# A change to a kernel

A Trainium2 kernel in raw Bass. Each change is traced through the code before it is run; then its result is given, and at the end why.

## The inputs

From the reference program:

~~~python
D_MODEL = 1024
BATCH = 1
SEQ = 256
DEPTH = 2
N_MIXERS = 2
N_RWKV_LAYERS = (DEPTH + 1) // 2
N_GMLP_LAYERS = DEPTH // 2
N_MEM = 256
RWKV_HEAD = 64
RWKV_HEADS = D_MODEL // RWKV_HEAD
LORA_DECAY = 64
LORA_AAA = 64
LORA_GATE = 160
GN_EPS = 64e-5
GMLP_CHUNK = 128
GMLP_WIDTH = 2 * D_MODEL
GMLP_GROUP_DIM = 128
GMLP_GROUPS = GMLP_WIDTH // GMLP_GROUP_DIM
XATTN_HEADS = 4
XATTN_HEAD_DIM = D_MODEL // XATTN_HEADS
D_FF = 2816
RMS_EPS = 1e-6
N_A_LAYERS = DEPTH // 2
N_B_LAYERS = DEPTH - N_A_LAYERS
A_HEADS = 8
A_KEY_DIM = 128
A_VAL_DIM = D_MODEL // A_HEADS
A_FORGET_DIM = A_HEADS * A_KEY_DIM
A_VAL_WIDTH = A_HEADS * A_VAL_DIM
A_IN_WIDTH = 2 * A_FORGET_DIM + 2 * A_VAL_WIDTH
A_CHUNK = 64
B_WINDOWS = (128, 512, 2048)
B_DILATIONS = (1, 4, 16)
B_GROUPS = 3
B_HEADS = 16
B_HEAD_DIM = D_MODEL // B_HEADS
B_QKV_WIDTH = B_GROUPS * B_HEADS * B_HEAD_DIM
B_BLOCK = 128
NUM_BUCKETS = 32
MAX_DISTANCE = 2048
EPS = 1e-6
_drawn_inputs = setup_inputs
def setup_inputs(seed=0):
    out = dict(first_inputs(seed))
    for name, value in second_inputs(seed + 1).items():
        if name != "x":
            out[name + "_2"] = value
    return out
def setup_inputs(seed=0):
    import zlib
    import numpy as np
    out = dict(_drawn_inputs(seed))
    spreads = {}
    factors = {'mem_norm': 4.624,
     'xattn_norm': 7.285,
     'rwkv_w1': 3.633,
     'rwkv_w2': 3.595,
     'rwkv_k_k': 2.846,
     'rwkv_ln_b': 6.795,
     'gmlp_v_norm': 5.664,
     'k_gain_2': 4.108,
     'b_q_gain_2': 3.857}
    for name, (base, spread) in spreads.items():
        noise = np.random.default_rng([zlib.crc32(name.encode()), seed]).standard_normal(out[name].shape)
        drawn = base * np.exp(spread * noise) if base else spread * noise
        out[name] = __import__('jax').numpy.asarray(drawn.astype(out[name].dtype))
    for name, factor in factors.items():
        out[name] = (out[name] * factor).astype(out[name].dtype)
    return out
~~~

## The kernel

This version passes the check below. Parts that the changes do not touch are left out, as marked.

~~~python
from contextlib import ExitStack
import math
import numpy as np
import concourse.bass as bass
from concourse import mybir
F32 = mybir.dt.float32
F32R = mybir.dt.float32r
I32 = mybir.dt.int32
ALU = mybir.AluOpType
ACT = mybir.ActivationFunctionType
AX = mybir.AxisListType
P = 128
T = 256
D = 1024
NC = D // P
F = 2816
FC = F // P
RING = 4
WIDE = FC // 2
# ... lines 20 to 28 left out
    def wait(self, eng, label):
        eng.wait_ge(self.sem, self.counts.get(label, 1))
class Stage:
    def __init__(self, name, tiles, per_tile, width):
        self.name, self.tiles, self.per_tile, self.width = name, tiles, per_tile, width
        self.slabs = tiles * per_tile
        self.iters = self.slabs // RING
        assert self.slabs % RING == 0
def pack_columns(names_and_widths):
    at, out = 0, {}
    for name, width in names_and_widths:
# ... lines 40 to 50 left out
COL, N_COLS = pack_columns(VECTORS)
# ... lines 52 to 54 left out
GROUPS = 3
# ... lines 56 to 93 left out
def plan(blocks):
    st = []
# ... lines 96 to 121 left out
    base, row = 0, {8: 0, WIDE: 0}
    for s in out:
        s.base, s.row = base, row[s.width]
# ... lines 125 to 131 left out
GAIN_OF = {"ffn0": "ffn1_norm0", "rwkv": "mix_norm0", "xattn0": "xattn_norm0", "ffn1": "ffn2_norm0",
# ... lines 133 to 135 left out
UNSPLIT = ("final_norm", "mix_norm0")
def run(eng, stage, body, between=None):
# ... lines 138 to 153 left out
class Resources:
    def __init__(self, nc, ctx, io, counts):
# ... lines 156 to 161 left out
        self.hi = sb("hi", [P, RING, WIDE * P], F32R)
        self.lo = sb("lo", [P, RING, WIDE * P], F32R)
# ... lines 164 to 172 left out
        self.base = -(-nc.sbuf_base // 64) * 64
# ... lines 174 to 190 left out
        self.bank = [ctx.enter_context(nc.psum_tensor(f"bank{b}", [P, 512], F32)) for b in range(8)]
# ... lines 192 to 194 left out
        self.lo_ready = sem("lo_ready")
        self.slab_used = sem("slab_used")
        self.banks_freed = sem("banks_freed")
# ... lines 198 to 215 left out
        self.act_done = Steps(sem("mixer_activations"), counts.setdefault("mixer_activations", {}))
        self.dve_done = Steps(sem("mixer_vectors"), counts.setdefault("mixer_vectors", {}))
        self.pool_done = Steps(sem("mixer_pool"), counts.setdefault("mixer_pool", {}))
        self.loads_before = 0
    def at(self, name, offset, shape, dt=F32):
# ... lines 221 to 226 left out
    def v1(self, name, c):
# ... lines 228 to 230 left out
class Shared:
# ... lines 232 to 238 left out
    def act_hi(self, act, s, q, width, turn):
        k, w = self.k, width * P
        if not width:
            return
        act.wait_ge(k.landed[q], 16 * (turn + 1))
        if not (isinstance(s, int) and s < RING):
            act.wait_ge(k.slab_used, s - (RING - 1))
        act.activation(k.hi[:, q, :w], k.raw[:, q, :w], ACT.Copy).then_inc(k.hi_ready, 1)
    def dve_lo(self, dve, s, q, width):
        k = self.k
        if not width:
            return
        w = width * P
        dve.wait_ge(k.hi_ready, s + 1)
        dve.tensor_tensor(k.lo[:, q, :w], k.raw[:, q, :w], k.hi[:, q, :w].bitcast(F32),
                          ALU.subtract).then_inc(k.lo_ready, 1)
    def sp_stage(self, sp, st):
        k = self.k
        src, w = (k.io["w8"], 8 * P) if st.width == 8 else (k.io["w11"], WIDE * P)
        def body(i, _):
            for q in range(RING):
                s = st.base + RING * i + q
                if not (isinstance(s, int) and s < RING):
                    sp.wait_ge(k.lo_ready, s - (RING - 1))
                sp.dma_start(k.raw[:, q, :w], src[bass.ds(st.row + RING * i + q, 1), :, :].rearrange(
                    "a p w -> p (a w)")).then_inc(k.landed[q], 16)
        first = 1 if st.base == 0 else 0
# ... lines 266 to 275 left out
    def pe_slab(self, pe, s, bank, moving, ready=None, chunks=range(NC), first=True, whole=True, spare=3):
        k, q = self.k, s % RING
        pe.wait_ge(k.lo_ready, s + 1)
        pe.wait_ge(k.banks_freed, RING + s + 1 - spare)
        out = bank[:, :T]
        for kc in chunks:
            if ready:
                ready(kc)
            xh, xl = moving(kc)
            wh, wl = (w[:, q, kc * P:(kc + 1) * P] for w in (k.hi, k.lo))
            last = kc == NC - 1
            pe.matmul(out, wh, xh, start=first and kc == 0, stop=False)
            pe.matmul(out, wh, xl, start=False, stop=False)
            mm = pe.matmul(out, wl, xh, start=False, stop=last)
        if whole:
            mm.then_inc(k.slab_used, 1)
    def keys_hi(self, act, c):
        k = self.k
        act.activation(k.Kh[:, c, :], k.X[:, c, :], ACT.Copy, scale=k.v1("kv_norm", c)).then_inc(k.kv_hi, 1)
    def keys_lo(self, dve, c):
        k = self.k
        dve.wait_ge(k.kv_hi, c + 1)
        dve.scalar_tensor_tensor(k.Kl[:, c, :], k.X[:, c, :], k.v1("kv_norm", c), k.Kh[:, c, :].bitcast(F32),
                                 ALU.mult, ALU.subtract).then_inc(k.kv_lo, 1)
    def act_stage(self, act, st, follow=None, between=None):
        k = self.k
        def body(i, ahead):
            for q in range(RING):
                if follow:
# ... lines 305 to 311 stand in the diff
                if chunks.start and middle:
                    middle()
                for q in range(2):
                    s, last = st.base + q, chunks.stop == st.width
                    if not last:
                        pe.wait_ge(k.lo_ready, s + 1)
                        pe.wait_ge(k.banks_freed, s + 1)
                    for kc in chunks:
                        ready(0, kc)
                        xh, xl = moving(0, kc)
                        wh, wl = (w[:, q, kc * P:(kc + 1) * P] for w in (k.hi, k.lo))
                        pe.matmul(k.bank[q][:, :T], wh, xh, start=kc == 0, stop=False)
                        pe.matmul(k.bank[q][:, :T], wh, xl, start=False, stop=False)
                        mm = pe.matmul(k.bank[q][:, :T], wl, xh, start=False, stop=last)
                    if last:
                        mm.then_inc(k.slab_used, 1)
        def body(i, skip=0):
            for q in range(skip, RING):
                s, kg = st.base + RING * i + q, q % st.per_tile
                pe.wait_ge(k.lo_ready, s + 1)
                if kg == 0:
                    pe.wait_ge(k.banks_freed, s + 1)
                out = k.bank[q - kg][:, :T]
                for kc in range(st.width):
                    if q < st.per_tile:
                        ready(kg, kc)
                    xh, xl = moving(kg, kc)
                    wh, wl = (w[:, q, kc * P:(kc + 1) * P] for w in (k.hi, k.lo))
                    first, last = kg == kc == 0, kg == st.per_tile - 1 and kc == st.width - 1
                    pe.matmul(out, wh, xh, start=first, stop=False)
# ... lines 342 to 352 stand in the diff
        elif after_first:
            first_pair(None if late else after_first)
            body(0, 2)
            if late:
                after_first()
            with pe.Fori(1, st.iters) as i:
                body(i)
        else:
            with pe.Fori(0, st.iters) as i:
                body(i)
    def pe_first_stage(self, pe, st, late=False):
        self.split_n["pe"] += NC
        self.pe_stage_h(pe, st, lambda: self.norm(pe, "pe"), late)
    def pe_stage_h(self, pe, st, after_first=None, late=False, rest=False):
        k, n = self.k, self.split_n["pe"] - NC
        self.pe_stage(pe, st, lambda kg, kc: (k.Hh[:, kc, :], k.Hl[:, kc, :]),
                      lambda kg, kc: pe.wait_ge(k.h_lo, n + kc + 1), after_first=after_first, late=late, rest=rest)
    def dve_project(self, dve, st, dest, scaled=True, before=None, between=None):
        k = self.k
        if scaled:
            dve.wait_ge(k.rstd_ready, self.norm_n["dve"])
        def body(i, ahead):
            for q in range(RING):
                s = st.base + RING * i + q
                dve.wait_ge(k.slab_used, s + 1)
                if before:
                    before(i, q)
                if scaled:
                    ins = dve.tensor_tensor(dest(i, q), k.bank[q][:, :T], k.R[:], ALU.mult)
                else:
                    ins = dve.tensor_copy(dest(i, q), k.bank[q][:, :T])
                ins.then_inc(k.banks_freed, 1)
                self.dve_lo(dve, s + RING, q, ahead)
        run(dve, st, body, between)
    def prep(self, eng, e, src, gain, c, split=True, square=True, wait=None):
        k = self.k
        ns, nq = self.split_n[e] + c, self.square_n[e] + c
        if e == "act":
            if wait:
                wait(c)
            if split:
                eng.activation(k.Hh[:, c, :], src[:, c, :], ACT.Copy, scale=k.v1(gain, c)).then_inc(k.h_hi, 1)
# ... lines 395 to 413 left out
    def prep_all(self, eng, e, src, gain, split=True, square=True, wait=None):
        for c in range(NC):
            self.prep(eng, e, src, gain, c, split, square, wait)
        self.prepped(e, split, square)
    def prepped(self, e, split=True, square=True):
        self.split_n[e] += NC * split
        self.square_n[e] += NC * square
    def act_resid(self, act, st, gain, keys=False):
        k, split = self.k, gain not in UNSPLIT
        for c in range(NC):
# ... lines 424 to 426 left out
            if gain:
                self.prep(act, "act", k.X, gain, c, split,
                          wait=lambda _: act.wait_ge(k.banks_freed, RING + s + st.per_tile))
# ... lines 430 to 437 left out
    def dve_resid(self, dve, st, coef, gain, keys=False):
        k, split = self.k, gain not in UNSPLIT
        late = st.per_tile == 1
        def prepare(c):
            dve.wait_ge(k.banks_freed, RING + st.base + (c + 1) * st.per_tile)
            self.prep(dve, "dve", k.X, gain, c, split)
        for c in range(NC):
            s = st.base + c * st.per_tile
            dve.wait_ge(k.slab_used, s + st.per_tile)
            dve.scalar_tensor_tensor(k.X[:, c, :], k.bank[s % RING][:, :T], coef, k.X[:, c, :],
                                     ALU.mult, ALU.add).then_inc(k.banks_freed, st.per_tile)
# ... lines 449 to 486 left out
class FeedForward:
    def __init__(self, sh, name, order, nxt, keys_next=False, keys_now=False):
        self.sh, self.k, self.n, self.next_gain = sh, sh.k, order, nxt
        self.keys_next, self.keys_now = keys_next, keys_now
        self.st_in, self.st_out = sh.stage[f"ffn_in{name[3]}"], sh.stage[f"ffn_out{name[3]}"]
    def pe(self, pe):
        sh, k = self.sh, self.k
        sh.pe_first_stage(pe, self.st_in, late=self.n == 0)
        done = 2 + FC * self.n
        sh.pe_stage(pe, self.st_out,
                    lambda kg, kc: (k.Ah[:, kg * WIDE + kc, :], k.Al[:, kg * WIDE + kc, :]),
                    lambda kg, kc: pe.wait_ge(k.al_ready, done + WIDE * kg + kc + 1))
    def act(self, act):
        sh, k, st = self.sh, self.k, self.st_in
# ... lines 501 to 503 left out
        def body(i, ahead):
            for j in range(2):
                m, s = 2 * i + j, st.base + RING * i + 2 * j
                g = FC * self.n + m
                turn = st.base // RING + i + 1
                act.wait_ge(k.gate_scaled, g + 1)
                act.wait_ge(k.a_ready, g + 1)
                act.activation(k.sgate[:, j, :], k.gate[:, j, :], ACT.Silu).then_inc(k.silu_done, 1)
                sh.act_hi(act, s + RING, 2 * j, ahead, turn)
                sh.act_hi(act, s + 1 + RING, 2 * j + 1, ahead, turn)
                act.wait_ge(k.a_ready, g + 3)
                act.activation(k.Ah[:, bass.ds(m, 1), :].rearrange("p a t -> p (a t)"), k.act32[:, j, :],
                               ACT.Copy).then_inc(k.ah_ready, 1)
        run(act, st, body)
        sh.act_resid(act, self.st_out, self.next_gain, self.keys_next)
    def dve(self, dve):
        sh, k, st = self.sh, self.k, self.st_in
# ... lines 521 to 525 left out
        def body(i, ahead):
            for j in range(2):
                m, s = 2 * i + j, st.base + RING * i + 2 * j
                g = FC * self.n + m
                dve.wait_ge(k.slab_used, s + 1)
                dve.wait_ge(k.silu_done, g + 1)
                dve.tensor_tensor(k.gate[:, j, :], k.bank[2 * j][:, :T], k.R[:], ALU.mult).then_inc(k.gate_scaled, 1)
                sh.dve_lo(dve, s + RING, 2 * j, ahead)
                dve.wait_ge(k.slab_used, s + 2)
                dve.wait_ge(k.a_ready, g + 1)
                dve.tensor_tensor(k.up[:, j, :], k.bank[2 * j + 1][:, :T], k.R[:], ALU.mult).then_inc(k.banks_freed, 2)
                dve.wait_ge(k.silu_done, g + 3)
                dve.wait_ge(k.banks_freed, RING + s + 2)
                dve.wait_ge(k.al_ready, g + 1)
                dve.tensor_tensor(k.act32[:, j, :], k.sgate[:, j, :], k.up[:, j, :], ALU.mult).then_inc(k.a_ready, 1)
                sh.dve_lo(dve, s + 1 + RING, 2 * j + 1, ahead)
                dve.wait_ge(k.ah_ready, g + 1)
                dve.wait_ge(k.a_ready, g + 3)
                dve.tensor_tensor(k.Al[:, bass.ds(m, 1), :].rearrange("p a t -> p (a t)"), k.act32[:, j, :],
                                  k.Ah[:, bass.ds(m, 1), :].rearrange("p a t -> p (a t)").bitcast(F32),
                                  ALU.subtract).then_inc(k.al_ready, 1)
        run(dve, st, body)
        sh.dve_resid(dve, self.st_out, 0.5, self.next_gain, self.keys_next)
class Memory:
    def __init__(self, sh):
        self.sh, self.k, self.st = sh, sh.k, sh.stage["mem_kv"]
# ... lines 552 to 554 left out
    def pe_half(self, pe, i):
        sh, k, n = self.sh, self.k, self.sh.split_n["pe"]
        s, half = i // 2, i % 2
        sh.pe_slab(pe, self.st.base + s, k.bank[s], lambda kc: (k.Hh[:, kc, :], k.Hl[:, kc, :]),
                   (lambda kc: pe.wait_ge(k.h_lo, n + kc + 1)) if s == 0 else None, chunks=range(4 * half, 4 * half + 4),
                   first=half == 0, whole=half == 1, spare=RING)
    def pe_rest(self, pe):
        sh = self.sh
        sh.split_n["pe"] += NC
        sh.pe_stage_h(pe, self.st, rest=True)
    def pe_values(self, pe):
        k = self.k
        for b in range(4):
            pe.wait_ge(k.banks_freed, RING + self.st.base + NC + 2 * b + 2)
            for j in range(4):
                c, half = 2 * b + j // 2, j % 2
                ins = pe.transpose(k.bank[4 + b][:, j * P:(j + 1) * P], self.VT[:, c, half * P:(half + 1) * P], k.ident)
            k.pe_done.done(ins, f"mem.vt{b}")
# ... lines 573 to 580 left out
        st = self.st
        self.sh.act_hi(act, st.base + s + RING, s % RING, st.width if s + RING < st.slabs else st.ahead, (st.base + s) // RING + 1)
    def dve_slab(self, dve, s):
        sh, k, st = self.sh, self.k, self.st
        at, q = st.base + s, s % RING
# ... lines 586 to 588 left out
        dve.wait_ge(k.slab_used, at + 1)
        dve.tensor_tensor(out, k.bank[q][:, :T], k.R[:], ALU.mult).then_inc(k.banks_freed, 1)
# ... lines 591 to 598 left out
class CrossAttention:
    HEADS, DH = 4, 256
    def __init__(self, sh, name, nxt):
        self.sh, self.k, self.name, self.next_gain = sh, sh.k, name, nxt
# ... lines 603 to 610 left out
        self.st = k.at(n + "st", a + 32 * KB, [P, 4, 4, 2])
    def pe(self, pe):
        sh, k, n = self.sh, self.k, self.name
        sh.pe_first_stage(pe, self.sq)
        def scores(h):
            pe.wait_ge(k.banks_freed, RING + self.sq.base + 2 * h + 2)
            if h == 0:
                pe.wait_ge(k.rstd_ready, sh.norm_n["pe"])
                k.act_done.wait(pe, "mem.v3")
# ... lines 620 to 656 left out
        sh, k, n = self.sh, self.k, self.name
# ... lines 658 to 681 left out
        sh, k, n = self.sh, self.k, self.name
# ... lines 683 to 709 left out
class GatedMlp:
    G = 16
    def __init__(self, sh, name, nxt):
        self.sh, self.k, self.next_gain = sh, sh.k, nxt
# ... lines 714 to 716 left out
        self.U, self.V = self.UV[:, :self.G, :], self.UV[:, self.G:, :]
# ... lines 718 to 731 left out
        sh, k, G = self.sh, self.k, self.G
# ... lines 733 to 763 left out
        sh, k, st = self.sh, self.k, self.uv
# ... lines 765 to 788 left out
    def dve(self, dve):
        sh, k, st = self.sh, self.k, self.uv
# ... lines 791 to 802 left out
        for b in range(8):
            k.pe_done.wait(dve, f"g.sv{b}")
            ps = k.bank[4 + b % 4][:].rearrange("p (g c t) -> p g c t", g=2, c=2)
            bs = self.BS[:, 2 * b:2 * b + 2, :].unsqueeze(2).broadcast_to([P, 2, 2, P])
# ... lines 807 to 820 left out
        self.sh, self.k, self.next_gain = sh, sh.k, nxt
# ... lines 822 to 836 left out
class Hgrn2:
    H = 8
    def __init__(self, sh, name, nxt):
        self.sh, self.k, self.next_gain = sh, sh.k, nxt
# ... lines 841 to 843 left out
        self.Q, self.CUM, self.K, self.V, self.G = (big(n, a + 8 * KB * j) for j, n in enumerate(("Q", "CUM", "K", "V", "G")))
# ... lines 845 to 853 left out
    def pe(self, pe):
        sh, k, H = self.sh, self.k, self.H
# ... lines 856 to 893 left out
        for b in range(4):
# ... lines 895 to 902 left out
            for j in range(2):
                h = 2 * b + j
                v0, v1 = self.VT[:, 0, h * P:(h + 1) * P], self.VT[:, 1, h * P:(h + 1) * P]
# ... lines 906 to 924 left out
    def act(self, act):
        sh, k, H = self.sh, self.k, self.H
# ... lines 927 to 931 left out
        def project(x, dst=None):
            st = sh.stage[f"hgrn_{x}"]
            def silu(i, q):
                act.wait_ge(k.banks_freed, RING + st.base + RING * i + q + 1)
                a = dst[:, bass.ds(RING * i + q, 1), :].rearrange("p a t -> p (a t)")
                act.activation(a, a, ACT.Silu).then_inc(k.proj_act, 1)
            sh.act_stage(act, st, silu if dst else None)
# ... lines 939 to 978 left out
    def dve(self, dve):
        sh, k, H, C = self.sh, self.k, self.H, self.C
# ... lines 981 to 994 left out
        def project(x, dst):
            sh.dve_project(dve, sh.stage[f"hgrn_{x}"],
                           lambda i, q: dst[:, bass.ds(RING * i + q, 1), :].rearrange("p a t -> p (a t)"))
# ... lines 998 to 1086 left out
class Dilated:
    ORDER = tuple((x, g) for x in "kqv" for g in range(GROUPS))
    def __init__(self, sh, name, nxt):
        self.sh, self.k, self.next_gain = sh, sh.k, nxt
        k, a = sh.k, sh.k.A0
        nc = k.nc
        self.base = sh.stage["dil_k0"].base
        self.so = sh.stage["dil_o"]
        self.K = [k.at(f"dK{z}", a + 3 * z * KB, [P, GROUPS, T]) for z in range(2)]
# ... lines 1096 to 1103 left out
        self.st = k.at("dst", a + 37 * KB, [P, 4, 2, 2])
# ... lines 1105 to 1124 left out
        sh, k = self.sh, self.k
# ... lines 1126 to 1130 left out
    def pe(self, pe):
        sh, k = self.sh, self.k
# ... lines 1133 to 1165 left out
        moving = lambda kc: (self.Oh[:, kc, :], self.Ol[:, kc, :])
        ready = lambda kc: k.dve_done.wait(pe, f"d.ol{kc}")
# ... lines 1168 to 1170 left out
        sh.pe_slab(pe, s, k.bank[0], moving, ready, chunks=range(last - 1), whole=False)
# ... lines 1172 to 1199 left out
    def pe_values(self, pe, c):
        k = self.k
        k.dve_done.wait(pe, f"d.v{c}")
        k.act_done.wait(pe, f"d.rq{c}")
        if c:
            k.dve_done.wait(pe, f"d.o{2 * c - 1}")
        if c >= 2:
            k.dve_done.wait(pe, f"d.ol{c - 2}")
        for half in range(2):
            for g in range(GROUPS):
                j = GROUPS * half + g
                out = k.bank[7][:, j * P:(j + 1) * P] if j < 4 else k.bank[3][:, (j - 4) * P:(j - 3) * P]
                ins = pe.transpose(out, self.VF[:, g, half * P:(half + 1) * P], k.ident)
        k.pe_done.done(ins, f"d.vt{c}")
# ... lines 1214 to 1250 left out
        for half in range(2):
# ... lines 1252 to 1257 left out
    def pe_heads(self, pe, c):
# ... lines 1259 to 1261 left out
        if c == NC - 1:
            k.dve_done.wait(pe, f"d.ol{c - 1}")
        for half in range(2):
# ... lines 1265 to 1267 left out
        sh, k = self.sh, self.k
# ... lines 1269 to 1340 left out
        k.act_done.done(act.activation(r, r, ACT.Exp, scale=-0.5), f"d.rq{c}")
    def act_values(self, act, c):
        k = self.k
        k.pe_done.wait(act, f"d.vt{c}")
        flat = self.VT[:].rearrange("p h g f -> p (h g f)")
# ... lines 1346 to 1350 left out
        for half in range(2):
# ... lines 1352 to 1368 left out
    def dve(self, dve):
        sh, k = self.sh, self.k
        d = lambda ins, label: k.dve_done.done(ins, label)
        kg, qg = (k.vec[:, COL[n]:COL[n] + GROUPS] for n in ("k_gain", "q_gain"))
        d(dve.scalar_tensor_tensor(self.GG[:], kg, HEAD ** -0.5, qg, ALU.mult, ALU.mult), "d.gg")
        for c in range(NC):
            z = c % 2
            for i, (x, g) in enumerate(self.ORDER):
# ... lines 1377 to 1379 left out
                dve.wait_ge(k.slab_used, s + 1)
# ... lines 1381 to 1387 left out
                ins.then_inc(k.banks_freed, 1)
                if g == GROUPS - 1:
                    dve.wait_ge(k.banks_freed, RING + s + 1)
# ... lines 1391 to 1433 left out
        for half in range(2):
# ... lines 1435 to 1444 left out
        for half in range(2):
# ... lines 1446 to 1453 left out
class Rwkv7:
# ... lines 1455 to 1457 left out
        self.sh, self.k, self.next_gain = sh, sh.k, nxt
        k = sh.k
        self.st = {x: sh.stage[f"rwkv_{x}"] for x in "rkvo"}
# ... lines 1461 to 1463 left out
        self.split = {"r": (big("Sah", 16, F32R), big("Sal", 24, F32R)), "v": (big("Sbh", 32, F32R), big("Sbl", 40, F32R))}
# ... lines 1465 to 1467 left out
        self.R, self.K, self.V, self.SIG, self.A, self.G = (big(n, kb) for n, kb in
            (("R", 72), ("K", 80), ("V", 48), ("SIG", 88), ("A", 96), ("G", 56)))
# ... lines 1470 to 1506 left out
    def pe(self, pe):
        sh, k, st = self.sh, self.k, self.st
        sh.norm(pe, "pe")
# ... lines 1510 to 1516 stand in the diff
        k.dve_done.wait(pe, "r.xw1")
# ... lines 1518 to 1524 left out
        for x, bank, cols in (("g", 7, slice(0, 128)), ("h", 4, slice(128, 160))):
# ... lines 1526 to 1543 left out
        for pair in range(4):
            n = 8 + pair
            k.act_done.wait(pe, f"r.l2{n - 4}")
            for j in range(2):
                out, f = k.bank[4 + pair][:, j * T:(j + 1) * T], slice((2 * pair + j) * P, (2 * pair + j + 1) * P)
# ... lines 1549 to 1561 stand in the diff
        sh.memory.pe_values(pe)
        sh.pe_stage(pe, st["o"], lambda kg, kc: (self.Oh[:, kc, :], self.Ol[:, kc, :]),
                    lambda kg, kc: k.dve_done.wait(pe, f"r.ol{kc}"))
    def pe_round(self, pe, n):
        steps = {}
        if 0 <= n < NC:
            steps.update(self.pe_invert(pe, n))
        if 0 <= n - 1 < NC:
            steps.update(self.pe_after(pe, n - 1))
# ... lines 1571 to 1585 stand in the diff
            if i == 0:
                k.dve_done.wait(pe, f"r.ct5{c}")
            if i == 4:
                k.act_done.wait(pe, f"r.x1{c}")
# ... lines 1590 to 1592 left out
            if i == 5:
                k.dve_done.wait(pe, f"r.gt{c}")
# ... lines 1595 to 1602 left out
    def pe_key_norm(self, pe, p):
        k = self.k
        k.act_done.wait(pe, f"r.sq{p}")
        if p >= 2:
            k.dve_done.wait(pe, f"r.g2a{p - 2}")
        elif p:
            k.dve_done.wait(pe, "r.max0")
        else:
            k.act_done.wait(pe, "r.l211")
        k.pe_done.done(pe.matmul(k.bank[7][:, :T], k.head_ones, self.SQ[:], start=True, stop=True), f"r.rb{p}")
    def pe_finish(self, pe, o):
        k = self.k
        def mean():
            k.act_done.wait(pe, f"r.y{o}")
            k.dve_done.wait(pe, f"r.ys{o}")
            if o + 2 < NC:
                k.dve_done.wait(pe, f"r.g1b{o + 2}")
# ... lines 1620 to 1622 left out
        def bs():
            k.dve_done.wait(pe, f"r.bp{o}")
            if o + 2 < NC:
                k.act_done.wait(pe, f"r.t1{o + 2}")
            k.pe_done.done(pe.matmul(k.bank[5][:, :T], k.head_ones, self.BP[:], start=True, stop=True), f"r.bs{o}")
        def var():
            k.act_done.wait(pe, f"r.ysq{o}")
            k.dve_done.wait(pe, f"r.ht{o}")
            k.pe_done.done(pe.matmul(k.bank[6][:, :T], k.head_ones, self.YSQ[:], start=True, stop=True), f"r.var{o}")
        return {"mean": mean, "bs": bs, "var": var}
    def pe_before(self, pe, c):
        k, z, AR = self.k, c % 2, self.ar(c)
        def l():
            if c >= 2:
                k.act_done.wait(pe, f"r.x1{c - 2}")
                k.act_done.wait(pe, f"r.y{c - 2}")
            else:
# ... lines 1640 to 1645 stand in the diff
                    ins = pe.matmul(k.bank[(2, 7)[e]][self.rows(i), hf * CHUNK:(hf + 1) * CHUNK], AR[f, hf, 0, i * CHUNK:(i + 1) * CHUNK],
                                    self.bk(c, 0)[f, at:at + CHUNK], start=True, stop=True, skip_group_check=True)
            k.pe_done.done(ins, f"r.l{c}")
        def gram(kind, banks, label):
            for hf in range(2):
                for e in range(2):
                    f = self.rows(e)
                    ins = pe.matmul(k.bank[banks[e]][:, hf * T:(hf + 1) * T], self.bk(c, kind)[f, hf * P:(hf + 1) * P],
                                    AR[f, hf, :, :].rearrange("p k t -> p (k t)"), start=True, stop=True)
# ... lines 1655 to 1661 stand in the diff
                k.dve_done.wait(pe, f"r.gt{c - 2}")
            elif c:
                k.dve_done.wait(pe, "r.g1b0")
            gram(0, (3, 4), f"r.g1{c}")
        def t1():
            if c >= 2:
# ... lines 1668 to 1673 stand in the diff
            k.pe_done.done(ins, f"r.t1{c}")
        def t2():
            if c >= 2:
# ... lines 1677 to 1682 stand in the diff
                    ins = pe.transpose(k.bank[6][:, o:o + P], self.bk(c, kind)[:, hf * P:(hf + 1) * P], k.ident)
            k.pe_done.done(ins, f"r.t2{c}")
        def g2():
            k.dve_done.wait(pe, f"r.l{c}")
            gram(1, (7, 2), f"r.g2{c}")
        return {"l": l, "g1": g1, "t1": t1, "t2": t2, "g2": g2}
# ... lines 1689 to 1695 left out
    def pe_invert(self, pe, c):
        k, z = self.k, c % 2
        D, DT, LN = self.D[z], self.DT[z], self.LN[z]
        steps = {}
        for lv in range(1, self.LEVELS + 1):
            a, b = self.level_banks(c, lv)
            def tiles(out, left, right):
                for u in range(4):
                    for i in range(2):
                        ins = pe.matmul(out[self.rows(i), u * 32:(u + 1) * 32], left(u, i), right(u, i),
                                        start=True, stop=True, skip_group_check=True)
# ... lines 1707 to 1712 stand in the diff
                else:
                    k.dve_done.wait(pe, f"r.cd{lv - 1}{c}")
# ... lines 1715 to 1730 left out
    def pe_after(self, pe, c):
        k, z, AR = self.k, c % 2, self.ar(c)
        AX, VT, BKT, LN, MQ = self.AX[z], self.VT[z], self.BKT[z], self.LN[z], self.MQ[z]
        nxt = c + 1 < NC
        half_of = {0: (0, 0), 1: (0, 2), 2: (1, 1)}
        def x1():
            k.dve_done.wait(pe, f"r.g2b{c + 1 if nxt else c}")
            if not nxt:
                k.act_done.wait(pe, f"r.x1{c - 1}")
            k.act_done.wait(pe, f"r.t1{c}")
# ... lines 1741 to 1747 left out
        def w():
            if nxt:
                k.dve_done.wait(pe, f"r.g1a{c + 1}")
            else:
                k.act_done.wait(pe, f"r.w{c - 1}")
            k.act_done.wait(pe, f"r.x1{c}")
# ... lines 1754 to 1760 left out
        def gt():
            k.act_done.wait(pe, f"r.w{c}")
            k.act_done.wait(pe, f"r.t2{c}")
            k.dve_done.wait(pe, f"r.yc{c - 1}" if c else "r.g1b1")
# ... lines 1765 to 1770 left out
        def u_():
            if c:
                k.dve_done.wait(pe, f"r.bv{c - 1}")
# ... lines 1774 to 1783 left out
        def zj(j):
            k.dve_done.wait(pe, f"r.u{c}" if j == 1 else f"r.z1{c}")
# ... lines 1786 to 1789 left out
        def ys():
            k.dve_done.wait(pe, f"r.z2{c}")
# ... lines 1792 to 1797 left out
        def ht():
# ... lines 1799 to 1807 left out
        def y():
            if c + 3 < NC:
                k.dve_done.wait(pe, f"r.max{c + 3}")
            elif nxt:
                k.dve_done.wait(pe, f"r.g2a{c + 1}")
# ... lines 1813 to 1822 left out
    def act(self, act):
        sh, k, st = self.sh, self.k, self.st
# ... lines 1825 to 1835 left out
        def split(x, src):
# ... lines 1837 to 1851 left out
        for n in range(12):
# ... lines 1853 to 1859 left out
            else:
                dst, b = (self.SIG, "w0") if kind == "w" else (self.A, "a0")
                for j in range(2):
                    c = 2 * pair + j
                    d(act.activation(dst[:, c, :], k.bank[4 + n % 4][:, j * T:(j + 1) * T], ACT.Sigmoid, bias=k.v1(b, c)), f"r.l2{n}")
        split("v", self.XV)
        act.preload_act_table_set("natural_log_exp_and_others")
        def first_keys():
# ... lines 1868 to 1877 stand in the diff
        for s in range(2, sh.memory.st.slabs):
            sh.memory.act_slab(act, s)
        sh.memory.act_values(act)
        sh.act_resid(act, st["o"], self.next_gain)
    def act_keys(self, act, p):
# ... lines 1883 to 1886 left out
        d(act.activation(self.SQ[:], self.K[:, p, :], ACT.Square, scale=k.v1("k_k", p)), f"r.sq{p}")
        d(act.activation(self.KN[:], self.K[:, p, :], ACT.Copy, scale=k.v1("k_k", p)), f"r.kn{p}")
        d(act.activation(self.TA[:], self.A[:, p, :], ACT.Identity, bias=self.OMA[:, p:p + 1], scale=k.v1("k_a", p)), f"r.ta{p}")
        d(act.activation(self.NA[:], self.A[:, p, :], ACT.Copy, scale=-1.0), f"r.na{p}")
    def act_round(self, act, n):
        k = self.k
        d = lambda ins, label: k.act_done.done(ins, label)
# ... lines 1894 to 1899 stand in the diff
        if n == NC - 1:
            k.pool_done.wait(act, f"r.B{NC - 1}")
        splits(0, 1)
        if after:
            k.pe_done.wait(act, f"r.x1{a}")
            d(act.activation(self.AX[a % 2][:, 1], k.bank[2][:, :T].rearrange("p (u f) -> p u f", u=4), ACT.Copy), f"r.x1{a}")
        if post:
            k.dve_done.wait(act, f"r.yc{o}")
# ... lines 1908 to 1915 left out
        if pre:
# ... lines 1917 to 1921 left out
            k.dve_done.wait(act, f"r.max{p}")
            d(act.activation(self.SS[:], self.SS[:], ACT.Ln), f"r.lnk{p}")
# ... lines 1924 to 1929 stand in the diff
            k.act_done.wait(act, f"r.lny{o}")
            d(act.activation(self.RS[:], self.RS[:], ACT.Exp, scale=-0.5), f"r.rs{o}")
# ... lines 1932 to 1941 left out
        if before:
            z = b % 2
# ... lines 1944 to 1951 stand in the diff
        if before:
            k.pe_done.wait(act, f"r.t2{b}")
# ... lines 1954 to 1959 stand in the diff
            k.dve_done.done(ins, label)
        def dw(ins, label):
# ... lines 1962 to 1965 left out
        def mixed(x, j, dst):
            for c in range(NC):
                d(dve.scalar_tensor_tensor(dst[:, c, :], self.DX[:, c, :], k.v1(f"mu{j}", c), self.H[:, c, :], ALU.mult, ALU.add),
# ... lines 1969 to 1982 left out
        def low(x, src):
            for half in range(2):
                sl = slice(4 * half, 4 * half + 4)
                k.act_done.wait(dve, f"r.{x}hi{half}")
                d(dve.tensor_tensor(self.split[x][1][:, sl, :], src[:, sl, :], self.split[x][0][:, sl, :].bitcast(F32), ALU.subtract), f"r.{x}lo")
        flat = lambda t: (lambda i, q: t[:, bass.ds(RING * i + q, 1), :].rearrange("p a t -> p (a t)"))
# ... lines 1989 to 1995 left out
        sh.dve_project(dve, st["r"], flat(self.R), scaled=False)
# ... lines 1997 to 1999 left out
        k.act_done.wait(dve, "r.vhi0")
        low("v", self.XV)
# ... lines 2002 to 2010 stand in the diff
        sh.dve_resid(dve, st["o"], 1.0, self.next_gain)
    def dve_round(self, dve, n):
        steps = {}
        if 0 <= n < NC:
            steps.update(self.dve_invert(dve, n))
        if 0 <= n - 1 < NC:
            steps.update(self.dve_after(dve, n - 1))
        if 0 <= n + 1 < NC:
            steps.update(self.dve_before(dve, n + 1))
        if n + 2 < NC:
            steps.update(self.dve_keys(dve, n + 2))
        if 0 <= n - 2 < NC:
            steps.update(self.dve_finish(dve, n - 2))
        if 0 <= n - 3 < NC:
            steps["ol"] = lambda: self.dve_low(dve, n - 3)
        mem = self.sh.memory
        if n == NC - 1:
            k = self.k
            k.pool_done.wait(dve, f"r.B{n}")
# ... lines 2030 to 2037 stand in the diff
            self.sh.prepped("dve")
        if n == NC:
            self.sh.norm_exp(dve, "dve")
# ... lines 2041 to 2046 stand in the diff
            if p:
# ... lines 2048 to 2052 left out
        def largest():
            k.pe_done.wait(dve, f"r.rb{p}")
            k.dve_done.done(dve.tensor_scalar(self.SS[:], k.bank[7][:, :T], 1e-24, None, ALU.max), f"r.max{p}")
        def kn():
# ... lines 2057 to 2059 left out
    def dve_finish(self, dve, o):
        k = self.k
        def yc():
            k.pe_done.wait(dve, f"r.mean{o}")
            if o:
                k.dve_done.wait(dve, f"r.ol{o - 1}")
# ... lines 2066 to 2068 left out
        def bv():
            k.pe_done.wait(dve, f"r.bs{o}")
            k.dve_done.done(dve.tensor_tensor(self.BV[:], k.bank[5][:, :T], self.V[:, o, :], ALU.mult), f"r.bv{o}")
        def yn():
            k.act_done.wait(dve, f"r.rs{o}")
            k.dve_done.done(dve.scalar_tensor_tensor(self.YC[:], self.YC[:], k.v1("ln_w", o), self.RS[:], ALU.mult, ALU.mult), f"r.yn{o}")
        def total():
            k.dve_done.wait(dve, f"r.yn{o}")
# ... lines 2077 to 2082 left out
    def dve_before(self, dve, c):
# ... lines 2084 to 2090 left out
        def gram(kind, e, bank):
            def step():
# ... lines 2093 to 2101 left out
    def dve_invert(self, dve, c):
        k, z = self.k, c % 2
        steps = {}
# ... lines 2105 to 2124 left out
    def dve_after(self, dve, c):
        k = self.k
        def gt():
            k.pe_done.wait(dve, f"r.gt{c}")
# ... lines 2129 to 2140 left out
        def ht():
            k.pe_done.wait(dve, f"r.ht{c}")
            r = self.ar(c)[:, :, 1, :]
            k.dve_done.done(dve.tensor_tensor(r, r, k.bank[6][:, :T].rearrange("p (h t) -> p h t", h=2), ALU.add), f"r.ht{c}")
        def ys():
            k.pe_done.wait(dve, f"r.ys{c}")
# ... lines 2147 to 2150 left out
        def bp():
            if c:
                k.pe_done.wait(dve, f"r.bs{c - 1}")
# ... lines 2154 to 2156 left out
    def pool(self, pool):
        sh, k, st = self.sh, self.k, self.st
        d = lambda ins, label: k.pool_done.done(ins, label)
        k.dve_done.wait(pool, "r.vlo")
# ... lines 2161 to 2174 left out
    def pool_round(self, pool, n):
# ... lines 2176 to 2180 left out
        def chunks(t):
            return t.rearrange("p (h i t) -> p h i t", h=2, i=2)
        if p < NC:
# ... lines 2184 to 2187 left out
            if p >= 2:
                k.pe_done.wait(pool, f"r.t2{p - 2}")
            if p >= 5:
                k.dve_done.wait(pool, f"r.yc{p - 5}")
# ... lines 2192 to 2198 left out
        if 0 <= b < NC:
            z = b % 2
            ident4 = bcast(self.DIAG[:, 2, :], 4)
            k.dve_done.wait(pool, f"r.g1b{b}")
# ... lines 2203 to 2227 left out
def program(nc, io, blocks, counts):
    with ExitStack() as ctx:
        k = Resources(nc, ctx, io, counts)
        sh = Shared(k, blocks)
        first = GAIN_OF[[b for b in blocks if b != "mem"][0]]
        st0 = sh.stages[0]
        memory = Memory(sh) if "mem" in blocks else None
        sh.memory = memory
        body = make_blocks(sh, blocks)
# ... lines 2237 to 2239 left out
        def _(sp):
# ... lines 2241 to 2252 left out
            sp.wait_ge(k.banks_freed, RING + sh.n_slabs)
# ... lines 2254 to 2282 left out
        def _(dve):
            dve.sem_inc(k.banks_freed, RING)
# ... lines 2285 to 2360 left out
    for st in plan(blocks)[0]:
# ... lines 2362 to 2370 left out
def extra_layout(out, a):
# ... lines 2372 to 2375 left out
    for x in "wag":
        w1 = a[f"rwkv_{x}1"][0]
# ... lines 2378 to 2397 left out
~~~

## The check

Each version is built for the chip and then run in the instruction-level simulator with its race detector on. The run must end, and the outputs must be finite and agree with the reference within bounds. A version can fail by a data race, a semaphore race, a deadlock, NaN or inf, wrong values, a read of memory that it has not written, or a refusal by the build. The simulator fills memory that was never written with NaN and refuses most reads of bytes that still belong to an earlier tile.

## Change 1, to the kernel above

~~~diff
--- before.py
+++ after.py
@@ -305,7 +305,7 @@
                     follow(i, q)
                 self.act_hi(act, st.base + RING * i + q + RING, q, ahead, st.base // RING + i + 1)
         run(act, st, body, between)
-    def pe_stage(self, pe, st, moving, ready, between=None, after_first=None, late=False, rest=False):
+    def pe_stage(self, pe, st, moving, ready, between=None, after_first=None, late=False, rest=False, chunks_first=False):
         k = self.k
         def first_pair(middle):
             for chunks in (range(st.width - 1), range(st.width - 1, st.width)):
@@ -342,11 +342,29 @@
                     pe.matmul(out, wh, xl, start=False, stop=False)
                     mm = pe.matmul(out, wl, xh, start=False, stop=last)
                 mm.then_inc(k.slab_used, 1)
+        def by_chunks():
+            for kc in range(st.width):
+                ready(0, kc)
+                for q in range(RING):
+                    if kc == 0:
+                        pe.wait_ge(k.lo_ready, st.base + q + 1)
+                        pe.wait_ge(k.banks_freed, st.base + q + 1)
+                    xh, xl = moving(0, kc)
+                    wh, wl = (w[:, q, kc * P:(kc + 1) * P] for w in (k.hi, k.lo))
+                    pe.matmul(k.bank[q][:, :T], wh, xh, start=kc == 0, stop=False)
+                    pe.matmul(k.bank[q][:, :T], wh, xl, start=False, stop=False)
+                    mm = pe.matmul(k.bank[q][:, :T], wl, xh, start=False, stop=kc == st.width - 1)
+                    if kc == st.width - 1:
+                        mm.then_inc(k.slab_used, 1)
         if between:
             assert st.iters == 2
             body(0)
             between()
             body(1)
+        elif chunks_first:
+            by_chunks()
+            with pe.Fori(1, st.iters) as i:
+                body(i)
         elif rest:
             with pe.Fori(1, st.iters) as i:
                 body(i)
@@ -1510,7 +1528,8 @@
         def project(x, between=None):
             hi, lo = self.split[x]
             sh.pe_stage(pe, st[x], lambda kg, kc: (hi[:, kc, :], lo[:, kc, :]),
-                        lambda kg, kc: k.dve_done.wait(pe, f"r.rlo{kc}" if x == "r" else f"r.{x}lo"), between)
+                        lambda kg, kc: k.dve_done.wait(pe, f"r.rlo{kc}" if x == "r" else f"r.{x}lo"), between,
+                        chunks_first=x == "r")
         project("r")
         pe.wait_ge(k.mixer_loads, self.loads)
         pe.wait_ge(k.rstd_ready, sh.norm_n["pe"])
@@ -1549,13 +1568,8 @@
                 pe.matmul(out, self.G2[:, 0, f], self.LG[:, 0, :], start=True, stop=False)
                 ins = pe.matmul(out, self.G2[:32, 1, f], self.LG[:32, 1, :], start=False, stop=True)
             k.pe_done.done(ins, f"r.l2{n}")
-        def first_gram():
-            self.pe_round(pe, -1)
-            k.dve_done.wait(pe, "r.g2b0")
-        project("k", lambda: self.pe_round(pe, -2))
-        project("v", first_gram)
-        pe.wait_ge(k.banks_freed, RING + st["v"].base + NC)
-        for n in range(NC + 2):
+        project("k")
+        for n in range(-2, NC + 2):
             self.pe_round(pe, n)
         sh.memory.pe_rest(pe)
         k.dve_done.wait(pe, f"r.yn{NC - 1}")
@@ -1571,15 +1585,38 @@
         if 0 <= n + 1 < NC:
             steps.update(self.pe_before(pe, n + 1))
         if n + 2 < NC:
-            steps["rb"] = lambda: self.pe_key_norm(pe, n + 2)
+            steps["rb0" if n == -2 else "rb"] = lambda: self.pe_key_norm(pe, n + 2)
         if 0 <= n - 2 < NC:
             steps.update(self.pe_finish(pe, n - 2))
         if n >= NC:
             steps.update(self.pe_memory(pe, n))
-        for step in ("e1", "x1", "mean", "bs", "c1", "m0", "w", "m1", "e2", "gt", "u", "rb", "m2", "c2", "z1", "m3", "var", "e3", "ht",
-                     "y", "c3", "m4", "z2", "g1", "m5", "e4", "ys", "l", "c4", "t1", "e5", "g2", "c5", "t2"):
+        steps.update(self.pe_values(pe, n))
+        for step in ("rb0", "v0", "v1", "e1", "v4", "x1", "mean", "bs", "c1", "v5a", "m0", "w", "m1", "e2", "gt", "u", "v5b", "rb", "v6a", "m2", "c2", "v6b", "z1", "m3",
+                     "var", "e3", "v7", "ht", "y", "c3", "m4", "z2", "g1", "v2", "m5", "e4", "ys", "l", "c4", "v3a", "t1", "e5", "g2",
+                     "v3b", "c5", "t2"):
             if step in steps:
                 steps[step]()
+    def pe_values(self, pe, n):
+        k, sh, base = self.k, self.sh, self.st["v"].base
+        hi, lo = self.split["v"]
+        banks = (0, 1, 0, 1, 2, 4, 6, 5)
+        free = {4: (k.dve_done, "r.g2b0"), 5: (k.dve_done, "r.g1b0"), 6: (k.act_done, "r.t20"), 7: (k.act_done, "r.t10")}
+        def part(s, half=None):
+            if half != 1 and s in free:
+                free[s][0].wait(pe, free[s][1])
+            if s == 0:
+                k.dve_done.wait(pe, "r.vlo")
+            chunks = range(NC) if half is None else range(4 * half, 4 * half + 4)
+            sh.pe_slab(pe, base + s, k.bank[banks[s]], lambda kc: (hi[:, kc, :], lo[:, kc, :]), chunks=chunks,
+                       first=half != 1, whole=half != 0, spare=2 if s in (2, 3) else RING)
+        if n == -2:
+            return {"v0": lambda: part(0), "v1": lambda: part(1)}
+        if n == -1:
+            return {"v2": lambda: part(2), "v3a": lambda: part(3, 0), "v3b": lambda: part(3, 1)}
+        if n == 0:
+            return {"v4": lambda: part(4), "v5a": lambda: part(5, 0), "v5b": lambda: part(5, 1), "v6a": lambda: part(6, 0),
+                    "v6b": lambda: part(6, 1), "v7": lambda: part(7)}
+        return {}
     def pe_memory(self, pe, n):
         k, sh, c = self.k, self.sh, NC - 1
         def half(i):
@@ -1640,6 +1677,8 @@
                 k.dve_done.wait(pe, f"r.max{c + 1}")
                 if c == 1:
                     k.dve_done.wait(pe, "r.g2b0")
+            if c == 1:
+                pe.wait_ge(k.banks_freed, RING + self.st["v"].base + 5)
             for hf in range(2):
                 for i, e in ((0, 0), (1, 1), (1, 0), (0, 1)):
                     f, at = self.rows(e), hf * P + i * CHUNK
@@ -1655,7 +1694,9 @@
             k.pe_done.done(ins, label)
         def g1():
             if c == 0:
-                pe.wait_ge(k.banks_freed, RING + self.st["v"].base + RING)
+                pe.wait_ge(k.banks_freed, RING + self.st["v"].base)
+            elif c == 1:
+                pe.wait_ge(k.banks_freed, RING + self.st["v"].base + 6)
             k.pool_done.wait(pe, f"r.B{c}")
             if c >= 2:
                 k.act_done.wait(pe, f"r.w{c - 2}")
@@ -1668,6 +1709,9 @@
                 k.dve_done.wait(pe, f"r.ys{c - 2}")
             elif c:
                 k.act_done.wait(pe, "r.t10")
+                pe.wait_ge(k.banks_freed, RING + self.st["v"].base + 8)
+            else:
+                pe.wait_ge(k.banks_freed, RING + self.st["v"].base + 1)
             for hf in range(2):
                 pe.transpose(k.bank[5][:, hf * P:(hf + 1) * P], AR[:, hf, 0, :], k.ident)
                 ins = pe.transpose(k.bank[5][:, (2 + hf) * P:(3 + hf) * P], self.V[:, c, hf * P:(hf + 1) * P], k.ident)
@@ -1677,6 +1721,7 @@
                 k.dve_done.wait(pe, f"r.ht{c - 2}")
             elif c:
                 k.act_done.wait(pe, "r.t20")
+                pe.wait_ge(k.banks_freed, RING + self.st["v"].base + 7)
             for kind in range(2):
                 for hf in range(2):
                     o = (2 * kind + hf) * P
@@ -1707,6 +1752,8 @@
                 return ins
             def e(lv=lv, a=a):
                 if lv == 1:
+                    if c == 0:
+                        pe.wait_ge(k.banks_freed, RING + self.st["v"].base + 4)
                     k.pool_done.wait(pe, f"r.d{c}")
                     if c:
                         k.dve_done.wait(pe, f"r.ct4{c - 1}")
@@ -1868,10 +1915,8 @@
             act.wait_ge(k.banks_freed, RING + st["k"].base + RING)
             k.dve_done.wait(act, "r.oma")
             self.act_keys(act, 0)
-            self.act_round(act, -2)
         sh.act_stage(act, st["k"], between=first_keys)
-        sh.act_stage(act, st["v"], between=lambda: self.act_round(act, -1))
-        for n in range(NC + 2):
+        for n in range(-2, NC + 2):
             self.act_round(act, n)
             if n == NC - 3:
                 act.dma_start(sh.memory.M[:], k.io["mem"]).then_inc(k.mem_loaded, 16)
@@ -1894,6 +1939,10 @@
         a, b, p, o = n - 1, n + 1, n + 2, n - 2
         after, before, pre, post = 0 <= a < NC, 0 <= b < NC, p < NC, 0 <= o < NC
         mem = self.sh.memory
+        def high(at, s):
+            if n == at:
+                base = self.st["v"].base
+                self.sh.act_hi(act, base + s + RING, s % RING, 8, (base + s) // RING + 1)
         def splits(*cs):
             for c in cs if n == NC - 1 else ():
                 mem.act_split(act, c)
@@ -1924,6 +1973,9 @@
             k.act_done.wait(act, f"r.lnk{p}")
             d(act.activation(self.SS[:], self.SS[:], ACT.Exp, scale=-0.5), f"r.rn{p}")
             d(act.activation(self.PT[:, p, :], self.PPX[:, :, CHUNK], ACT.Copy), f"r.pt{p}")
+        high(-2, 0)
+        high(0, 4)
+        high(0, 5)
         if post:
             k.pe_done.wait(act, f"r.var{o}")
             d(act.activation(self.RS[:], k.bank[6][:, :T], ACT.Ln, bias=k.col(C_GN_EPS), scale=1.0 / HEAD), f"r.lny{o}")
@@ -1944,8 +1996,12 @@
             k.pe_done.wait(act, f"r.t1{b}")
             d(act.activation(self.AX[z][:, 0], k.bank[5][:, :T].rearrange("p (u f) -> p u f", u=4), ACT.Copy), f"r.t1{b}")
             d(act.activation(self.VT[z][:], k.bank[5][:, T:].rearrange("p (h f) -> p h f", h=2), ACT.Copy), f"r.t1{b}")
+        high(-1, 2)
         if n >= -1 and p + 1 < NC or n == -2:
             self.act_keys(act, p + 1)
+        high(-2, 1)
+        high(0, 6)
+        high(0, 7)
         if post:
             k.pool_done.wait(act, f"r.yg{o}")
             d(act.activation(self.Oh[:, o, :], self.YC[:], ACT.Copy), f"r.oh{o}")
@@ -1954,6 +2010,7 @@
             src = k.bank[6][:].rearrange("p (k h f) -> p h k f", k=2, h=2)
             d(act.activation(self.BKT[z][:, 0:2, :, :], src, ACT.Copy, scale=k.col(LOW)), f"r.t2{b}")
             d(act.activation(self.BKT[z][:, 2, :, :], src[:, 0, :, :], ACT.Copy, scale=k.col(HIGH)), f"r.t2{b}")
+        high(-1, 3)
     def dve(self, dve):
         sh, k, st = self.sh, self.k, self.st
         def d(ins, label):
@@ -2002,9 +2059,8 @@
         k_a = k.vec[:, COL["k_a"]:COL["k_a"] + NC]
         d(dve.tensor_scalar(self.OMA[:], k_a, -1.0, 1.0, ALU.mult, ALU.add), "r.oma")
         k.act_done.wait(dve, "r.l27")
-        sh.dve_project(dve, st["k"], flat(self.K), scaled=False, between=lambda: self.dve_round(dve, -2))
-        sh.dve_project(dve, st["v"], flat(self.V), scaled=False, between=lambda: self.dve_round(dve, -1))
-        for n in range(NC + 3):
+        sh.dve_project(dve, st["k"], flat(self.K), scaled=False)
+        for n in range(-2, NC + 3):
             self.dve_round(dve, n)
         for s in range(4, sh.memory.st.slabs):
             sh.memory.dve_slab(dve, s)
@@ -2030,8 +2086,11 @@
             steps.update({f"m{c}": (lambda c=c: mem.dve_split(dve, c)) for c in range(NC)})
         if n == NC + 1:
             steps.update({"m1": lambda: mem.dve_slab(dve, 0), "m4": lambda: mem.dve_slab(dve, 1)})
-        for step in ("e1", "m0", "ol", "yc", "bv", "m1", "c1", "m2", "scan", "e2", "gt", "u", "max", "m3", "c2", "z1", "kn", "e3", "ht",
-                     "c3", "z2", "m4", "m5", "g1a", "g1b", "e4", "ys", "l", "c4", "yn", "m6", "e5", "sum", "g2a", "m7", "c5", "g2b", "bp"):
+        if -2 <= n <= 0:
+            for s in ((0, 1), (2, 3), (4, 5, 6, 7))[n + 2]:
+                steps[f"v{s}"], steps[f"w{s}"] = lambda s=s: self.dve_value(dve, s), lambda s=s: self.dve_next(dve, s)
+        for step in ("e1", "v4", "m0", "ol", "yc", "bv", "m1", "c1", "m2", "scan", "e2", "gt", "u", "v5", "max", "v0", "m3", "c2", "v6",
+                     "z1", "kn", "w0", "v1", "w1", "e3", "v7", "ht", "c3", "z2", "m4", "m5", "g1a", "g1b", "v2", "w4", "e4", "ys", "l", "w5", "c4", "w2", "v3", "w6", "w7", "yn", "m6", "e5", "sum", "g2a", "m7", "c5", "g2b", "w3", "bp"):
             if step in steps:
                 steps[step]()
         if n == NC - 1:
@@ -2041,6 +2100,12 @@
         if n == NC + 1:
             mem.dve_slab(dve, 2)
             mem.dve_slab(dve, 3)
+    def dve_value(self, dve, s):
+        k, at = self.k, self.st["v"].base + s
+        dve.wait_ge(k.slab_used, at + 1)
+        dve.tensor_copy(self.V[:, s, :], k.bank[(0, 1, 0, 1, 2, 4, 6, 5)[s]][:, :T]).then_inc(k.banks_freed, 1)
+    def dve_next(self, dve, s):
+        self.sh.dve_lo(dve, self.st["v"].base + s + RING, s % RING, 8)
     def dve_keys(self, dve, p):
         k = self.k
         def scan():
~~~

### Trace

1. Hunks in order.
   - `pe_stage` gains `chunks_first`.
   - `by_chunks` runs slabs 0..3 into banks 0..3 chunk by chunk, and `project("r")` uses it.
   - On PE, `project("k")` loses its middle round. `project("v")` and the wait for `RING + v.base + NC` are gone, and rounds run from -2.
   - The new `Rwkv7.pe_values` puts the eight v slabs in banks 0,1,0,1,2,4,6,5.
   - `l`, `g1`, `t1`, `t2` and `e` gain `banks_freed` waits.
   - ACT issues v's `act_hi` through `high`.
   - DVE issues `dve_value` and `dve_next` inside the rounds.
   - Semaphores touched include `lo_ready`, `hi_ready`, `slab_used`, `banks_freed`, `landed`. Below, B = v.base, and `banks_freed` counts 4 + slabs evacuated.

2. `by_chunks` for r. At kc=0 it waits for each q on `lo_ready >= base+q+1` and `banks_freed >= base+q+1`. The latter is 4 + (base+q-3), so slab base+q-4 has been evacuated. Could four open groups clear each other? Each has its own bank, and the start flag clears bits only in its own bank. `slab_used` rises at kc=7 in order q=0..3. The `r.rlo{kc}` splits precede DVE's r projection, so waiting for all four slabs blocks nothing. The loop then does i=1.

3. k without its middle. PE and DVE loop over both trips. ACT keeps `first_keys`, which waits for 4 + k.base + 4 and calls `act_keys(0)`. Its `sq0` feeds `rb0`, now after the whole k stage. K0..K3 are evacuated by DVE without any round, so nothing circles. The last k trip prepares v slabs 0..3 in hi and lo.

4. Round -2.
   - PE: `rb0` waits `r.sq0` and `r.l211`, then v0 goes to bank 0 on `banks_freed >= B+1` (slab B-4 out), and v1 to bank 1 on B+2.
   - ACT: `lnk0` after `max0`, then `rn0`, then `high(-2,0)`. It waits `slab_used >= (B+4)-3 = B+1`, which is v0, and writes hi slot 0. Next come `act_keys(1)` and `high(-2,1)`.
   - DVE: scan, max, v0, kn, w0, v1, w1.
   - Does w1 wait on ACT behind something DVE has yet to do? `act_keys(1)` follows only scan, max and kn among the printed DVE key steps, all before w1. Its own waits (1883 to 1886) are left out. Before the change, DVE's next k trip likewise waited for an `act_hi` that stood behind `act_keys(1)`, so the cut does not add a new dependence there.

5. Round -1.
   - PE: `rb1`, `g1(0)`, v2, `l(0)`, v3a, `t1(0)`, `g2(0)`, v3b, `t2(0)`.
   - `g1` waits 4+B, so k slabs have left banks 2 and 3; this also covers `l(0)` in bank 2. Bank 7 is protected by `max1`.
   - v2 uses `spare=2`: 4+(B+2)+1-2 = 4+B+1, so v0 has left bank 0. v3 gets 4+B+2, so v1 has left bank 1.
   - Between v3a and v3b the writes go to banks 5, 7 and 2, so bank 1's open sum is untouched; `first=half != 1` keeps the second half from restarting.
   - `t1(0)` reads V[0] and waits 4+B+1, the v0 copy.

6. Possible cycle in round -1. DVE order is scan, max, kn, g1a, g1b, v2, l, w2, v3, g2a, g2b, w3. w2 needs `high(-1,2)`, which follows ACT's `r.t10`. PE's `t1(0)` needs `l(0)` (max1), v3a (ready since round -2), and V[0], all met. v3 needs v3b, behind `g2(0)`, which waits `r.l0`; DVE's l is earlier. w3 needs `high(-1,3)` after `t2(0)`, which follows v3b. The chain runs forward.

7. Round 0 banks.
   - `e1` waits 4+B+4: v0..v3 have left banks 0 and 1. The body of `level_banks` is left out, so its banks cannot be checked.
   - v4, bank 2: waits `r.g2b0`, the reader of the g2 gram in bank 2; `l(1)` waits 4+B+5.
   - v5, bank 4: waits `r.g1b0`; `g1(1)` waits 4+B+6.
   - v6, bank 6: waits `r.t20`; `t2(1)` waits 4+B+7.
   - v7, bank 5: waits `r.t10`; `t1(1)` waits 4+B+8.
   - Every bank has both its earlier reader and its next writer tied.

8. Round 0 order.
   - PE: e1, v4, c1, v5a, e2, v5b, rb, v6a, c2, v6b, e3, v7, c3, g1, e4, l, c4, t1, e5, g2, c5, t2.
   - DVE: e1, v4, c1, scan, e2, v5, max, c2, v6, kn, e3, v7, c3, g1a, g1b, w4, e4, l, w5, c4, w6, w7, e5, g2a, c5, g2b.
   - w4 and w5 need `high(0,4)` and `high(0,5)`, which follow max2 and v4, v5: already past. w6 needs `high(0,6)`, after ACT's `r.t11`. PE reaches `t1(1)` after c4, whose DVE partners e4 and c4 precede w6.
   - `act_keys(3)` stands before it. The visible pool wait for p=2 is `r.t20`'s PE step, done in round -1. No cycle appears in the printed lines.

9. Slab ring. The `high` calls run 0,1 / 2,3 / 4,5,6,7, so `hi_ready` counts in slab order; `dve_next` runs w0..w7 in order too. `turn` is (B+s)//4+1, as in `act_stage`. lo slot q is overwritten only after `hi_ready`, itself after `slab_used`. SP still waits `lo_ready`. PE's v4..v7 need `lo_ready` B+5..B+8, supplied by w0..w3.

10. Same-engine reads. The Trainium skill says VectorE's drain does not protect a read after write. `bv` reads V[0] on DVE after waiting `r.bs0`; PE issues that after `t1(0)` and `t1(1)`, which waited on the copies' own increments. PE's V[c] for c >= 2 follows 4+B+8. The copies read PSUM and write SBUF, legal on DVE.

11. Lifetime of `Sbh`/`Sbl`. v now reads them until v7 in round 0. Rounds -2 and -1 already ran before the old second half of v, so their outputs cannot share those bytes safely even then. Round 1 on DVE follows v7, and on ACT follows `high(0,7)`, which waits B+8. ACT's `t1(1)` and `t2(1)` outputs sit behind the new waits. DVE's g1 and l outputs follow v7. Pool's round-0 targets and the addresses are left out.

12. Names. `free` labels `r.g2b0`, `r.g1b0`, `r.t20`, `r.t10` all exist. The paired lambdas bind `s=s`. Memory's own `pe_values` is another class. Every v and w key appears in the step tuples.

13. Weighing: no printed line leaves an access open or closes a cycle. The riskiest new access is v4..v7 borrowing banks 2, 4, 6 and 5, closed by `free` before and by the B+5..B+8 waits after. Remaining risk is in the unseen `level_banks`, pool targets and `act_keys` waits. The forecast is a pass.

Verdict before the run: it passes the check (chance of passing: 79 in 100).

### Result

The version passed the check.

## Why change 1 passed

A near version deadlocked:

~~~text
DeadlockException: Deadlock detected!
simulate(): machine quiescent with 26 timeline(s) still parked — deadlock:
  core 0 I-11633: parked on SemWait { wait: SyncWait { sync_type: semaphore, id: 105, ant_name: Some("lo_ready"), wait_mode: sem_ge_imm, wait_value: Some(84), wait_reg: None }, receive_overhead_ns: 12 }
  core 0 I-2043: parked on SemWait { wait: SyncWait { sync_type: semaphore, id: 137, ant_name: Some("mixer_vectors"), wait_mode: sem_ge_imm, wait_value: Some(114), wait_reg: None }, receive_overhead_ns: 35 }
[cut]
~~~

From that version to this one:

~~~diff
--- before.py
+++ after.py
@@ -2091,5 +2091,5 @@
                 steps[f"v{s}"], steps[f"w{s}"] = lambda s=s: self.dve_value(dve, s), lambda s=s: self.dve_next(dve, s)
         for step in ("e1", "v4", "m0", "ol", "yc", "bv", "m1", "c1", "m2", "scan", "e2", "gt", "u", "v5", "max", "v0", "m3", "c2", "v6",
-                     "z1", "kn", "w0", "v1", "w1", "e3", "v7", "ht", "c3", "z2", "m4", "m5", "g1a", "g1b", "v2", "w4", "e4", "ys", "l", "w5", "c4", "w2", "v3", "w6", "w7", "yn", "m6", "e5", "sum", "g2a", "m7", "c5", "g2b", "bp"):
+                     "z1", "kn", "w0", "v1", "w1", "e3", "v7", "ht", "c3", "z2", "m4", "m5", "g1a", "g1b", "v2", "w4", "e4", "ys", "l", "w5", "c4", "w2", "v3", "w6", "w7", "yn", "m6", "e5", "sum", "g2a", "m7", "c5", "g2b", "w3", "bp"):
             if step in steps:
                 steps[step]()
~~~

The fragile place is the hand-written DVE step tuple. `steps` holds `w3`, but only a name in the tuple runs. `dve_next(3)` splits slab B+7 (B is `v.base`) and gives one `lo_ready` increment. The listed `"g2b", "w3", "bp"` keeps it.

Entering the rounds, `lo_ready` stands at B+4. `w0`, `w1`, `w2` and `w3` bring it to B+8. In round 0 PE's `v7` runs `pe_slab` with s = B+7, which waits `lo_ready >= B+8`.

In the near version `w3` is missing, so the count stops at B+7. The next increment would come from `w4`, but on DVE `w4` stands after `v7`, whose `dve_value` waits `slab_used >= B+8`. PE's `v7` would give that increment, and PE is parked.

The message fits: `lo_ready` parked at 84, which is B+8 if B is 76. The printed shapes give 44 + 16 slabs for the first feed-forward and 8 each for r and k, so 76. The stage plan is left out, and SP's load of slab B+11 waits for the same value, so the parked instruction is likely PE or SP. The wait on `mixer_vectors` 114 is likely an engine held behind stalled DVE. The deciding rule is from the code: a `sem_ge` wait needs an increment that is not behind its own waiter.

The trace in hindsight. The forecast was right. Step 9 decided it, with "lo_ready B+5..B+8, supplied by w0..w3"; step 12 checked "Every v and w key appears in the step tuples", and step 6 placed `w3` behind v3b. 

The round 0 chain in step 8 rested partly on left-out `act_keys` waits and pool steps, step 4 on unseen `act_keys` lines, step 7 on the unseen body of `level_banks`, and step 11 on unseen addresses. The pass settles these doubts for the simulator; a run on a chip is not run.

To carry over. When a loop's per-slab work is scattered into named steps run from an ordered tuple, check that each name is listed, and that each increment a wait counts on stands before any step that depends on that wait.
